# A change to a kernel

A Trainium2 kernel in raw Bass. Each change is traced through the code before it is run; then its result is given, and at the end why.

## The inputs

From the reference program:

~~~python
D_MODEL = 1024
BATCH = 1
SEQ = 256
DEPTH = 2
CHUNK = 64
Q_BLOCK = 128
HEAD_DIM = 64
N_HEADS_TOTAL = D_MODEL // HEAD_DIM
N_HEADS_B = N_HEADS_TOTAL // 4
N_HEADS_A = (N_HEADS_TOTAL - N_HEADS_B) // 2
N_HEADS_C = N_HEADS_TOTAL - N_HEADS_A - N_HEADS_B
DIFF_QK_DIM = HEAD_DIM // 2
DIFF_V_DIM = HEAD_DIM
WIDTH_A = N_HEADS_A * HEAD_DIM
WIDTH_B = N_HEADS_B * DIFF_V_DIM
WIDTH_C = N_HEADS_C * HEAD_DIM
B_QK_WIDTH = N_HEADS_B * 2 * DIFF_QK_DIM
D_MIX = WIDTH_A + WIDTH_B + WIDTH_C
IN_COLS = 3 * WIDTH_A + 2 * B_QK_WIDTH + WIDTH_B + 3 * WIDTH_C
LEFT_CHUNKS = 8
BAND = (LEFT_CHUNKS + 1) * CHUNK
REL_CLIP = 128
D_FF = 2816
NORM_EPS = 1e-6
NEG_INF = -1e30
FFN_RESIDUAL_WEIGHT = 0.5
MEM_LEN = 256
NSA_HEADS = 8
NSA_GROUPS = 2
NSA_HEAD_DIM = 64
CMP_BLOCK = 32
CMP_STRIDE = 16
CMP_HIDDEN = 4 * NSA_HEAD_DIM
SEL_BLOCK = 64
N_SEL = 16
WINDOW = 512
NSA_QBLOCK = 64
FORCE_SCORE = 1e4
GLA_HEADS = 4
GLA_HEAD_DK = 64
GLA_HEAD_DV = 128
GLA_RANK = 16
GLA_TAU = 16.0
def setup_inputs(seed=0):
    out = dict(first_inputs(seed))
    for name, value in second_inputs(seed + 1).items():
        if name != "x":
            out[name + "_2"] = value
    return out
def setup_inputs(seed=0):
    import zlib
    import numpy as np
    out = dict(_drawn_inputs(seed))
    spreads = {}
    factors = {'diff_lambda_q1': 3.687,
     'diff_lambda_k1': 8.0,
     'mem_2': 2.956,
     'ln_mix_2': 8.0,
     'b_merge_2': 8.0,
     'nsa_q_norm_2': 8.0,
     'nsa_k_norm_2': 8.0,
     'cmp_pe_2': 30.772,
     'gla_b_gate_2': 8.0,
     'gla_norm_2': 8.0,
     'mem_norm_2': 8.0,
     'mem_w_kv_2': 2.824,
     'mem_q_norm_2': 8.0,
     'mem_k_norm_2': 8.0,
     'ln_mlp_2': 5.934}
    for name, (base, spread) in spreads.items():
        noise = np.random.default_rng([zlib.crc32(name.encode()), seed]).standard_normal(out[name].shape)
        drawn = base * np.exp(spread * noise) if base else spread * noise
        out[name] = jnp.asarray(drawn.astype(out[name].dtype))
    for name, factor in factors.items():
        out[name] = (out[name] * factor).astype(out[name].dtype)
    return out
~~~

## The kernel

This version passes the check below. Parts that the changes do not touch are left out, as marked.

~~~python
import math
from collections import Counter
from contextlib import ExitStack
from dataclasses import dataclass
from typing import Any
import numpy as np
import concourse.bass as bass
from concourse import mybir
F32 = mybir.dt.float32
F32R = mybir.dt.float32r
BF16 = mybir.dt.bfloat16
I32 = mybir.dt.int32
# ... lines 13 to 15 left out
P = 128
S = 256
MT = S // P
D = 1024
KD = D // P
L = 2
# ... lines 22 to 44 left out
SCORE, TURNED, OUT = (4, 5), 6, 7
SEG = ((0, P), (P, S))
BLOCKS = (0, P, 2 * P)
# ... lines 48 to 54 stand in the diff
    ("strip", 1, 0): "qk:d row:0", ("strip", 1, 1): "S:d0 F:d0 F:d1", ("strip", 1, 3): "take:1 T:d0",
    ("strip", 2, 0): "T:d1", ("strip", 2, 1): "O:d0 O:d1 S:d2 F:d2 F:d3", ("strip", 2, 3): "T:d2 take:2",
    ("strip", 3, 0): "T:d3", ("strip", 3, 1): "O:d2 O:d3 S:k0 log:k0 log:k1 norm:0",
    ("strip", 3, 2): "F:k0 F:k1 norm:1", ("strip", 3, 3): "T:k0 W:k0 norm:2",
# ... lines 59 to 66 left out
def diff_banks(strip):
    idle = 2 - 2 * (strip % 2)
    return (idle, idle + 1), SCORE
def mix1_order():
# ... lines 71 to 74 left out
    for piece in pieces:
# ... lines 76 to 80 left out
        for step in MIX1_STEPS.get(piece, "").split():
            what, at = step.split(":")
# ... lines 83 to 91 left out
Y2_TILE = {2: 0, 1: 4, 0: 8}
BRANCHES = (2, 0, 1)
ROWS2 = {2: (2, 0), 0: (2, 0), 1: (4, 6)}
def mix2_work():
    windows, prep, mem, memory_in, gla, nsa = (
        [(name, i) for i in range(9)] for name in ("windows", "prep", "mem", "memory_in", "gla", "nsa"))
    cmp = [("cmp", k // 4, k % 4) for k in range(8)]
# ... lines 99 to 105 stand in the diff
        "nq": (none, [memory_in[0]], none, [memory_in[1]]),
        "z3": ([prep[0]], none, [prep[1], windows[0], windows[1]], [prep[2]]),
        "mk": (none, [prep[3]], none, [mem[0]]),
        "mq": ([mem[1]], cmp[0:4] + [mem[2]], [mem[3]], [mem[4]]),
# ... lines 110 to 123 stand in the diff
def idle_banks(strip):
    return 2 - 2 * (strip % 2), 3 - 2 * (strip % 2)
# ... lines 126 to 199 left out
def memory(nc, T, stack):
    def sb(name, shape, dtype=F32):
# ... lines 202 to 205 left out
    return Memory(
# ... lines 207 to 211 left out
        y_hi=sb("y_hi", [P, 12, S], F32R),
        y_lo=sb("y_lo", [P, 12, S], F32R),
        big=sb("big", [P, 12904]),
        memkv=sb("memkv", [P, MT, 1024]),
        soft=sb("soft", [P, 2, 2, 512]),
# ... lines 217 to 222 left out
        psum=stack.enter_context(nc.psum_tensor("psum", [P, 8, 512], F32)),
    )
class Views:
    def __init__(self, M):
        big, special, extra, consts, small = M.big, M.special, M.extra, M.consts, M.small
        at = [0]
# ... lines 229 to 232 left out
        self.ident = consts[:, 0:P]
# ... lines 234 to 239 left out
        self.causal = consts[:, 640:896]
# ... lines 241 to 254 left out
        self.scale = self.x_cells[2]
# ... lines 256 to 265 left out
        self.stat = [[cell(8) for _ in range(3)] for _ in range(2)]
# ... lines 267 to 305 left out
        self.gr = tiles(big[:, 4688:5712])
        self.mq = tiles(big[:, 5712:6736])
        self.merge = tiles(big[:, 6736:12880])
# ... lines 309 to 315 left out
        self.gla_z, self.gla_sum = (
            a.rearrange("p (a t) -> p a t", a=2) for a in (big[:, 5712:6224], extra[:, 512:1024]))
        self.decays = [big[:, at:at + 1024].rearrange("p (l t) -> p l t", l=4) for at in (4688, 5712)]
        self.gla_prod = big[:, 0:1280]
        self.att_flat, self.att_off_flat = big[:, 1280:1536], extra[:, 1024:1280]
# ... lines 321 to 326 stand in the diff
        self.mem_rows = tiles(big[:, 10752:12800])
        self.mem_turned = flat(M.memkv).rearrange("p (k t) -> p k t", k=KD)
# ... lines 329 to 333 left out
        self.pc = extra[:, 1312:1568]
        self.pct = extra[:, 1568:1824]
        self.gates = extra[:, 1824:1872].rearrange("p (m c) -> p m c", m=MT)
# ... lines 337 to 367 left out
def sp_program(M, V, sem, landed):
    sp, T = M.nc.sync, M.T
    n = Counter()
    def piece():
        c = n["piece"]
        n["piece"] += 1
        slot, slot_hi = c % RING, c % RING_HI
        if c >= RING:
            sp.wait_ge(sem["used"], c - RING + 1)
        used = slice(0, 2 * half_width(c))
        sp.dma_start(M.raw[:, slot, used], T["stream"][c][:, used]).then_inc(landed[slot], 16)
    def load(target, source, name="par"):
# ... lines 380 to 402 left out
        for target, name in ((V.w2, "w2"), (V.w_gate, "w_gate"), (V.pe_rows, "pe"), (V.b_gate, "b_gate")):
# ... lines 404 to 406 left out
        for target, name in ((V.b_merge, "b_merge"), (V.gain12, "gain12")):
# ... lines 408 to 420 left out
                sp.wait_ge(sem["used"], 1)
# ... lines 422 to 435 left out
    for layer in range(L):
# ... lines 437 to 448 left out
    for layer in range(L):
# ... lines 450 to 466 left out
def half_width(c):
    at = (c - L * PIECES1) % PIECES2 if c >= L * PIECES1 else 0
    z3 = 4 * STRIPS2.index("z3")
    return WIDTH_Z3 if z3 <= at < z3 + 4 else PIECE // 2
def in_mixer(c):
    block, at = divmod(c, PIECES1) if c < L * PIECES1 else divmod(c - L * PIECES1, PIECES2)
# ... lines 473 to 475 left out
def by_halves(c):
    if c < L * PIECES1:
        return c % PIECES1 in (FFN_PIECES + 3, PIECES1 - FFN_PIECES + 3) or c > PIECES1 and c % PIECES1 == 3
    at = (c - L * PIECES1) % PIECES2
    return at in (3, PIECES2 - 8 * MLP_STRIPS - 1, PIECES2 - 8 * MLP_STRIPS + 3)
# ... lines 481 to 493 left out
        slot, slot_hi = c % RING, c % RING_HI
# ... lines 495 to 512 left out
                quarters += 1
                pool.wait_ge(sem["quarter"], quarters)
def pe_program(M, V, sem):
# ... lines 516 to 522 stand in the diff
    def wait_free(bank):
        if free[bank]:
            pe.wait_ge(sem[free[bank][0]], free[bank][1])
# ... lines 526 to 529 left out
    def strip_piece(c, j, a_hi, a_lo, bank, memory=None):
        pe.wait_ge(sem["lo"], c + 1)
        slot, slot_hi = c % RING, c % RING_HI
# ... lines 533 to 541 left out
        t.then_inc(sem["used"], 1)
    def turned_strip_piece(c, j, bank):
        pe.wait_ge(sem["lo"], c + 1)
        slot, slot_hi = c % RING, c % RING_HI
# ... lines 546 to 554 left out
        t.then_inc(sem["used"], 1)
    def rows_tile(c, m, kt, a_hi, a_lo, banks, start, stop, between=lambda: None):
        slot, slot_hi = c % RING, c % RING_HI
# ... lines 558 to 564 left out
    def rows(c, kt, a_hi, a_lo, banks, start, stop=False, second=lambda: None, right=lambda m: None):
# ... lines 566 to 571 left out
                t.then_inc(sem["rows"], 1)
        t.then_inc(sem["used"], 1)
# ... lines 574 to 586 left out
            t.then_inc(sem["used"], 1)
# ... lines 588 to 599 left out
        for pair in pairs:
# ... lines 601 to 617 left out
                    t.then_inc(sem["used"], 1)
# ... lines 619 to 622 left out
        slot, slot_hi = c % RING, c % RING_HI
# ... lines 624 to 656 left out
            t.then_inc(sem["used"], 1)
# ... lines 658 to 676 left out
            t.then_inc(sem["used"], 1)
# ... lines 678 to 681 left out
        for strip in range(2):
# ... lines 683 to 685 left out
    def feed_forward(c, strips, gated, n0, turn_next, begun=False):
# ... lines 687 to 709 left out
        done = halves_before(n0 + strips)
# ... lines 711 to 728 left out
            columns(1, 0, 1).then_inc(sem["used"], 1)
# ... lines 730 to 733 left out
                columns(1, i, 1, i == 3).then_inc(sem["used"], 1)
# ... lines 735 to 746 left out
                t.then_inc(sem["last"], 1)
        return c + 4
    def turn_qk(kind, first=0, end=4):
        for i, (src, col, count, _, _) in list(enumerate(V.qk_jobs(kind, M)))[first:end]:
# ... lines 751 to 758 left out
    def turn_blocks(slot, cols):
        pe.wait_ge(sem["prob"], nxt("prob"))
        wait_free("turned")
        for i, col in enumerate(cols):
            t = pe.transpose(psum[:, TURNED, i * P:i * P + P], soft[:, slot, 0, col:col + P], V.ident)
        t.then_inc(sem["pturn"], 1)
        free["turned"] = ("pt", nxt("taken"))
    def causal_outs(first, v, col, start, at=(0, 1, 2)):
        for i in range(2):
            pe.wait_ge(sem["pt"], nxt("pt"))
# ... lines 769 to 788 left out
    def mix1(layer, c0, turn_next):
# ... lines 790 to 805 left out
            pe.wait_ge(sem["prob"], nxt("prob", MT))
# ... lines 807 to 811 left out
            t.then_inc(sem["pturn"], MT)
# ... lines 813 to 817 left out
                pe.wait_ge(sem["pt"], nxt("pt"))
# ... lines 819 to 853 left out
            t.then_inc(sem["pturn"], 1)
            free["turned"] = ("logw", nxt("logw"))
            nxt("taken")
        def head_outs(kind, u):
            wait_free("out")
            at = VALUE_COL[kind][u // 2]
# ... lines 860 to 862 left out
        for step in mix1_order():
            what = step[0]
            if what == "strip":
                i, j = step[1:]
                strip_now = i
# ... lines 868 to 884 left out
                t.then_inc(sem["row"], 1)
# ... lines 886 to 937 left out
    def mix2(layer, c0, turn_next):
# ... lines 939 to 942 left out
        def evicted(i):
            before = i - 2
            if before < 0:
                return
            name = names[before]
            if name == "merge":
                pe.wait_ge(sem["z_merge"], 6 * layer + before - names.index("merge") + 1)
            else:
                pe.wait_ge(sem["z_" + name], layer + 1)
            if name == "nk":
                pe.wait_ge(sem["nsk"], layer + 1)
# ... lines 954 to 963 left out
        def mem_out(u):
            slot = u % 2
            pe.wait_ge(sem["pt"], nxt("pt"))
# ... lines 967 to 974 left out
        def gla_score(hp, u, strip):
# ... lines 976 to 978 left out
            banks = idle_banks(strip) if part else SCORE
            if part:
                evicted(strip + 1)
                wait_free("idle")
# ... lines 983 to 988 stand in the diff
            for hh, i in order:
                half = slice(64 * hh, 64 * hh + 64)
                if i is None:
                    if not hh:
                        wait_free("turned")
# ... lines 994 to 1013 left out
            if u == 2:
                free["turned"] = ("gread", 4 * n["gread"])
        def gla_out(hp, m):
            pe.wait_ge(sem["gread"], 4 * n["gread"])
# ... lines 1018 to 1023 stand in the diff
                t = pe.matmul(o, V.att[hh], V.gv[:, m, h * P:h * P + P], start=True, stop=not m, skip_group_check=True)
                if m:
# ... lines 1026 to 1029 left out
        def gla_step(i):
            if i == 0:
# ... lines 1032 to 1035 left out
                wait_free("turned")
# ... lines 1037 to 1040 left out
            elif i == 1:
# ... lines 1042 to 1047 left out
                free[0] = ("gabs", layer + 1)
            elif i >= 6:
                pair = i - 6
# ... lines 1051 to 1056 stand in the diff
                        t = pe.transpose(psum[:, SCORE[pair], k * S + m * P:k * S + m * P + P],
                                         V.gqk[:, m, col:col + P], V.ident)
                t.then_inc(sem["gt"], 1)
                free[pair] = ("y2lo", nxt("y2lo"))
        def nsa_step(i):
            h4 = V.hid[0].rearrange("p (k e n) -> p k e n", k=2, e=2)
            if i == 0:
                pe.wait_ge(sem["z_cmp"], layer + 1)
                wait_free("turned")
# ... lines 1066 to 1070 left out
            elif i == 2:
                pe.wait_ge(sem["cdve"], 8 * layer + 3)
                wait_free("turned")
# ... lines 1074 to 1078 left out
            elif i == 4:
                pe.wait_ge(sem["cdve"], 8 * layer + 6)
                wait_free("turned")
# ... lines 1082 to 1094 left out
        def nsa_score(u):
            if u == 0:
                pe.wait_ge(sem["qk"], ready_qk["nsa"])
                pe.wait_ge(sem["cdve"], 8 * layer + 8)
                wait_free(0)
                for m in range(MT):
                    for j in range(4):
                        t = pe.matmul(psum[:, SCORE[0], m * P + 32 * j:m * P + 32 * j + 32],
                                      qT[:, j, m * P:m * P + P], V.kbd, start=True, stop=True, skip_group_check=True)
                t.then_inc(sem["score"], 1)
                free[0] = ("cmin", layer + 1)
# ... lines 1106 to 1121 stand in the diff
            wait_free("out")
            if b == 0:
                pe.wait_ge(sem["cpt"], layer + 1)
                pe.matmul(psum[:, OUT, col:col + S], V.vb[:, j * P:j * P + P], V.pct, start=True, stop=False,
                          skip_group_check=True)
            causal_outs(1, [V.zz[:, :, b * P + 64 * g:b * P + 64 * g + 64] for g in range(2)], col, False)
            if b:
                free["out"] = ("y2lo", nxt("y2lo"))
        for step in mix2_order():
            what = step[0]
            if what == "strip":
                i, j = step[1:]
                name = names[i]
                if j == 0:
                    evicted(i)
                    wait_free("idle")
                    free["idle"] = None
                    strip_now = i
# ... lines 1140 to 1160 left out
            elif what == "windows":
# ... lines 1162 to 1165 left out
                for g in range(2):
                    for m in range(MT):
                        col = ((m * 2 + kv) * 2 + g) * 128
# ... lines 1169 to 1192 left out
            elif what == "gla_unit":
# ... lines 1194 to 1196 left out
                if m < MT:
                    for u in (2 * m, 2 * m + 1):
                        gla_score(hp, u, strip_now)
# ... lines 1200 to 1214 stand in the diff
                if b == 2 and i == 0:
                    wait_free("idle")
                    free["idle"] = None
                    evicted(len(names))
                    second = lambda: evicted(len(names) + 1)
                if b == 0 and i == 0:
                    pe.wait_ge(sem["branch"], 6 * layer + 1)
# ... lines 1222 to 1228 stand in the diff
                rows(piece[step], kt, y_hi, y_lo, ROWS2[b], i == 0, i == 3, second, right)
            elif what == "last_branch":
                kt = Y2_TILE[1] + 2
                pe.wait_ge(sem["y2lo"], 10 * layer + Y2_EVENT[kt + 1])
# ... lines 1233 to 1236 left out
                rows_tile(last_c + 1, 1, kt + 1, y_hi, y_lo, ROWS2[1], False, True,
                          lambda: turned_tile(V.merged, 0, range(2), (0, 1, 2, 3), "merged", 4 * layer)
                          ).then_inc(sem["used"], 1)
# ... lines 1240 to 1251 left out
    for layer in range(L):
# ... lines 1253 to 1260 left out
    for layer in range(L):
# ... lines 1262 to 1266 left out
def act_program(M, V, sem, landed):
    act, psum, T = M.nc.scalar, M.psum, M.T
    y_hi, soft = M.y_hi, M.soft
    n = Counter()
    pturn = {0: None, 1: None}
    def nxt(name, k=1):
        n[name] += k
        return n[name]
# ... lines 1275 to 1277 left out
    def load(target, source, name="par", **how):
# ... lines 1279 to 1281 left out
    def round_piece(c):
# ... lines 1283 to 1285 left out
        slot, slot_hi = c % RING, c % RING_HI
        act.wait_ge(landed[slot], 16 * (c // RING + (slot > 0)))
        if c >= RING_HI:
            act.wait_ge(sem["used"], c - RING_HI + 1)
        used = slice(0, 2 * half_width(c))
# ... lines 1291 to 1298 left out
        act.activation(y, t, ACT.Exp, scale=-0.5).then_inc(sem["guess"], 1)
# ... lines 1300 to 1302 left out
        for pair, bank in enumerate(banks):
# ... lines 1304 to 1335 left out
        own(act.activation(t, ss, ACT.Ln, scale=1.0 / D, bias=V.eps))
        act.activation(y, t, ACT.Exp, scale=-0.5).then_inc(sem["fguess"], 1)
# ... lines 1338 to 1342 left out
        own(act.activation(left, left, ACT.Copy, scale=1.0 / D, bias=EPS))
# ... lines 1344 to 1347 left out
        own(act.activation(t, right, ACT.Ln, scale=1.0 / D, bias=left))
        act.activation(y, t, ACT.Exp, scale=-0.5).then_inc(sem["fguess"], 1)
    def last_rows(c, n_kt, bank, norm, by_halves=False):
# ... lines 1351 to 1367 left out
    def feed_forward(c, strips, gated, n0, rstd, once=None):
# ... lines 1369 to 1379 left out
            act.wait_ge(sem["used"], c + 4)
# ... lines 1381 to 1388 left out
        def turn(c, s):
            bank = 4 if s == n0 else 2
            act.wait_ge(sem["used"], c)
            for g in range(kts // 2):
                kt = (s - n0) % 2 * kts + 2 * g
                act.wait_ge(sem["turned"], s + 1)
                act.activation(flat(y_hi[:, kt:kt + 2, :]), psum[:, bank + g, :], ACT.Copy).then_inc(sem["yhi"], 1)
# ... lines 1396 to 1418 left out
    def turn_qk(kind, first=0, end=4):
        for i, (_, _, count, target, scale) in list(enumerate(V.qk_jobs(kind, M)))[first:end]:
# ... lines 1421 to 1428 stand in the diff
            w = slice(col, col + width)
            act.wait_ge(sem["mn"], done + 1 + i)
            t = act.activation(prob[:, w], prob[:, w], ACT.Exp, scale=-1.0, bias=mn[:, i:i + 1], accum_out=total[:, i:i + 1])
        t.then_inc(sem["exp"], 1)
    def high_part(out, src, done, name, scale=1.0):
        act.wait_ge(sem[done[0]], done[1])
        act.activation(out, src, ACT.Copy, scale=scale).then_inc(sem[name], 1)
    def take(dst, bank, y, done):
        for m in range(MT):
            t = act.activation(dst[:, m, :], psum[:, bank + m, 0:dst.shape[2]], ACT.Copy, scale=y[:, m:m + 1])
        t.then_inc(sem[done], 1)
    def mix1(layer, c0, rstd):
        def stick_logs(u):
# ... lines 1442 to 1444 left out
            if u < 2:
                act.wait_ge(sem["pturn"], pturn[slot])
# ... lines 1447 to 1449 left out
        def diff_exponentials(strip):
            done = nxt("mn", 4 * MT) - 4 * MT
            for head, banks in enumerate(diff_banks(strip)):
                for j in range(2):
                    for m, (at, keys) in enumerate(DIFF_AT):
                        prob, (mn, total) = V.diff_soft[head][m][:, 0, S * j:S * j + keys], V.stat[m][0:2]
                        w = slice(2 * head + j, 2 * head + j + 1)
                        act.wait_ge(sem["mn"], done + 4 * head + (4 if j else 2 * m + 1))
# ... lines 1458 to 1460 left out
        for step in mix1_order():
            what = step[0]
            if what == "strip":
                strip_now = step[1]
# ... lines 1465 to 1471 left out
                act.wait_ge(sem["row"], layer + 1)
# ... lines 1473 to 1477 left out
                act.wait_ge(sem["used"], c0 + 4 * i + 4)
# ... lines 1479 to 1499 left out
                act.activation(w, w, ACT.Exp).then_inc(sem["pt"], 1)
            elif what == "O" and step[1] == "diff":
                nxt("o", MT)
            elif what == "O":
                kind, pair = step[1], step[2] // 2
                kt, col = (0 if kind == "band" else 5) + pair, S * (pair % 2)
# ... lines 1506 to 1517 left out
    def mix2(layer, c0, rstd):
# ... lines 1519 to 1543 left out
        def gla_step(i):
# ... lines 1545 to 1561 left out
            elif i >= 6:
                pair = i - 6
                kts = slice(4 + 2 * pair, 6 + 2 * pair)
                high_part(flat(y_hi[:, kts, :]), psum[:, SCORE[pair], :], ("gt", nxt("gt")), "y2hi", V.gla_gain)
        for step in mix2_order():
# ... lines 1567 to 1593 left out
                    act.wait_ge(sem["used"], piece["strip", i, 3] + 1)
# ... lines 1595 to 1599 left out
                    act.wait_ge(sem["used"], piece["strip", i, 3] + 1)
# ... lines 1601 to 1603 left out
                    act.wait_ge(sem["used"], piece["strip", i, 3] + 1)
# ... lines 1605 to 1621 left out
            elif what == "decay":
                hp, i = step[1:]
                if i in (1, 2):
# ... lines 1625 to 1627 left out
                    act.activation(e, e, ACT.Exp, scale=-1.0 / 16).then_inc(sem["decay"], 1)
            elif what == "nsa":
                i = step[1]
                if i == 1:
                    a = V.hid[1]
                    act.wait_ge(sem["cdve"], 8 * layer + 2)
                    act.activation(a, a, ACT.Exp, scale=-2.0 * math.sqrt(2.0 / math.pi)).then_inc(sem["cact"], 1)
                elif i == 3:
                    rsqrt([a[0:32, :] for a in V.c_cells])
                elif i == 5:
                    act.wait_ge(sem["gclip"], layer + 1)
                    act.activation(V.gates, V.gates, ACT.Exp, scale=-1.0).then_inc(sem["gexp"], 1)
                elif i == 6:
                    turn_qk("nsa", end=2)
# ... lines 1642 to 1659 stand in the diff
                b = step[1]
                if b == 2:
# ... lines 1662 to 1686 left out
        own(act.activation(ss, ss, ACT.Copy, scale=1.0 / D, bias=EPS))
        own(act.activation(t, ss, ACT.Ln))
        own(act.activation(y, t, ACT.Exp, scale=-0.5))
# ... lines 1690 to 1693 left out
        own(act.activation(t, t, ACT.Copy, scale=-0.5, bias=1.5))
# ... lines 1695 to 1697 left out
    def first_stage(gain):
# ... lines 1699 to 1738 left out
        own(act.activation(ss, ss, ACT.Copy, scale=1.0 / D, bias=EPS))
        own(act.activation(t, ss, ACT.Ln))
        own(act.activation(y, t, ACT.Exp, scale=-0.5))
        for m in range(MT):
# ... lines 1743 to 1746 left out
            last = act.activation(y[:, w], y[:, w], ACT.Copy, scale=t[:, w])
# ... lines 1748 to 1750 left out
    for layer in range(L):
# ... lines 1752 to 1761 left out
    for layer in range(L):
# ... lines 1763 to 1768 left out
    for m, w, done in ((0, slice(0, D), 2), (1, slice(0, 512), 3), (1, slice(512, D), 4)):
# ... lines 1770 to 1772 left out
def dve_program(M, V, sem):
    dve, psum, x = M.nc.vector, M.psum, M.x
    y_hi, y_lo, soft = M.y_hi, M.y_lo, M.soft
    n = Counter()
    prob_used = {0: None, 1: None, 2: None, 3: None}
    pt_used = {0: None, 1: None, 2: None, 3: None}
    lb_used = {0: None, 1: None}
    def nxt(name, k=1):
        n[name] += k
        return n[name]
    def wait_used(table, slot):
        if table[slot]:
            dve.wait_ge(sem[table[slot][0]], table[slot][1])
# ... lines 1786 to 1811 left out
        for pair, bank in enumerate(banks):
# ... lines 1813 to 1833 left out
        for pair, bank in enumerate(banks):
# ... lines 1835 to 1865 left out
    def add_norm(gain, bank, by_halves=False):
# ... lines 1867 to 1883 left out
            dve.wait_ge(sem["last"], half + 1)
            dve.tensor_tensor(x[:, 1, w], x[:, 1, w], psum[:, 6 + half, :], ALU.add).then_inc(sem["x"], 1)
    def feed_forward(c, strips, gated, n0, rstd, gain, once=None, last=False):
# ... lines 1887 to 1889 left out
        col = width if gated else 0
# ... lines 1891 to 1899 left out
        def turn(s):
# ... lines 1901 to 1908 left out
            t.then_inc(sem["turned"], 1)
        def low(s):
            bank = 4 if s == n0 else 2
            for g in range(kts // 2):
                kt = (s - n0) % 2 * kts + 2 * g
                dve.wait_ge(sem["yhi"], halves_before(s) + g + 1)
                dve.tensor_tensor(flat(y_lo[:, kt:kt + 2, :]), psum[:, bank + g, :],
                                  f32(flat(y_hi[:, kt:kt + 2, :])), ALU.subtract).then_inc(sem["ylo"], 1)
# ... lines 1917 to 1929 left out
        add_plain(4, 0, ("f", f))
        return c, add_last if last else lambda: add_plain(4, 1, ("used", c))
# ... lines 1932 to 1948 stand in the diff
        for i, (col, width) in enumerate(segments):
            w = slice(col, col + width)
            t = dve.tensor_scalar(prob[:, w], prob[:, w], inverse[:, i:i + 1], gates[i] if gates else 0.0, ALU.mult,
                                  ALU.mult if gates else ALU.add, accum_out=None if gates else V.unused[:, i:i + 1])
        t.then_inc(sem["prob"], 1)
    def take_turned(slot, width):
        dve.wait_ge(sem["pturn"], nxt("pturn"))
        prob_used[slot] = ("pturn", n["pturn"])
        wait_used(pt_used, slot)
        dve.tensor_copy(soft[:, slot, 1, 0:width], psum[:, TURNED, 0:width]).then_inc(sem["pt"], 1)
    def take(dst, bank, y, done):
        for m in range(MT):
            t = dve.tensor_scalar(dst[:, m, :], psum[:, bank + m, 0:dst.shape[2]], y[:, m:m + 1], None, ALU.mult)
        t.then_inc(sem[done], 1)
# ... lines 1963 to 1968 left out
        for bank, target, by, rows_by in ((0, M.qT[:, q, :], factor, rows_), (1, M.kT[:, k, :], 1.0, same)):
# ... lines 1970 to 1972 left out
    def mix1(layer, c0, rstd):
# ... lines 1974 to 1976 left out
        def score(kind, u):
            if kind == "stick":
                n["score"] += 2
            elif kind == "diff":
                dve.wait_ge(sem["score"], nxt("score"))
                for head, banks in enumerate(diff_banks(strip_now)):
                    for m, (at, keys) in enumerate(DIFF_AT):
                        table = V.alibi[:, u + head, (1 - m) * P:(1 - m) * P + keys]
                        wait_used(prob_used, 2 * head + m)
# ... lines 1986 to 1988 left out
                                                     V.stat[m][0][:, 2 * head + j:2 * head + j + 1]).then_inc(sem["mn"], 1)
# ... lines 1990 to 1992 left out
        def finish(kind, u):
# ... lines 1994 to 1996 left out
            elif kind == "diff":
                dve.wait_ge(sem["exp"], nxt("exp"))
                head, bank = u % 2, diff_banks(strip_now)[u % 2][1]
                for m, (at, keys) in enumerate(DIFF_AT):
                    prob = V.diff_soft[head][m][:, 0, 0:keys]
# ... lines 2002 to 2009 left out
                                             ALU.add).then_inc(sem["prob"], 1)
# ... lines 2011 to 2021 left out
                dve.wait_ge(sem["pturn"], nxt("pturn", MT))
# ... lines 2023 to 2027 left out
                                    psum[:, TURNED, at:at + keys]).then_inc(sem["pt"], 1)
# ... lines 2029 to 2032 left out
            dve.wait_ge(sem["pturn"], nxt("pturn"))
# ... lines 2034 to 2038 left out
        def outs(kind, u):
            for slot in range(2):
                pt_used[slot] = ("o", nxt("o"))
            kt, col = (0 if kind == "band" else 5) + u // 2, S * (u // 2 % 2)
# ... lines 2043 to 2062 left out
        for step in mix1_order():
            what = step[0]
            if what == "strip":
                strip_now = step[1]
            elif what == "take" and step[1] in TURNED_STRIPS:
                dve.wait_ge(sem["used"], c0 + 4 * step[1] + 4)
# ... lines 2069 to 2071 left out
                dve.wait_ge(sem["used"], c0 + 4 * i + 4)
# ... lines 2073 to 2101 left out
    def mix2(layer, c0, rstd):
# ... lines 2103 to 2106 left out
        done = {}
# ... lines 2108 to 2156 left out
        def mem_unit(t):
            if t < 4:
                slot, u = t % 2, t
                prob, mn = soft[:, slot, 0, :], V.stat[slot][0]
# ... lines 2161 to 2166 left out
                                      HUGE, ALU.mult, ALU.min, accum_out=mn[:, m:m + 1]).then_inc(sem["mn"], 1)
# ... lines 2168 to 2176 left out
        def gla_step(i):
# ... lines 2178 to 2211 left out
            elif i >= 6:
                pair = i - 6
                kts = slice(4 + 2 * pair, 6 + 2 * pair)
                dve.wait_ge(sem["y2hi"], nxt("y2hi"))
                dve.scalar_tensor_tensor(flat(y_lo[:, kts, :]), psum[:, SCORE[pair], :], V.gla_gain,
                                         f32(flat(y_hi[:, kts, :])), ALU.mult, ALU.subtract).then_inc(sem["y2lo"], 1)
        def decay(hp, i):
# ... lines 2219 to 2237 left out
        def taken(instruction):
# ... lines 2239 to 2261 left out
        def nsa_step(i):
# ... lines 2263 to 2296 left out
            elif i == 4:
# ... lines 2298 to 2304 left out
                dve.tensor_scalar(V.gates, V.zz[:, :, 256:280], -80.0, None, ALU.max).then_inc(sem["gclip"], 1)
# ... lines 2306 to 2309 left out
        def cmp_probs():
            g3 = lambda a, m: a[:, m * P:m * P + P].rearrange("p (h n) -> p h n", n=16)
            tab = lambda a, m: a[:, m, :].unsqueeze(1).broadcast_to((P, 8, 16))
            pc, mn16, sum16, inv16 = V.pc, V.mn16, V.sum16, V.inv16
            all3 = pc.rearrange("p (h n) -> p h n", n=16)
            wide = lambda a: a.unsqueeze(2).broadcast_to((P, 16, 16))
            dve.wait_ge(sem["score"], nxt("score"))
            for m in range(MT):
                t = dve.tensor_tensor(g3(pc, m), g3(psum[:, SCORE[0], :], m), tab(V.cmp_table, m), ALU.add)
            t.then_inc(sem["cmin"], 1)
            dve.wait_ge(sem["cmin"], layer + 1)
            own(dve.tensor_reduce(mn16, all3, AX.X, ALU.min))
            dve.tensor_tensor(all3, all3, wide(mn16), ALU.subtract).then_inc(sem["cshift"], 1)
        def cmp_finish():
            g3 = lambda a, m: a[:, m * P:m * P + P].rearrange("p (h n) -> p h n", n=16)
            tab = lambda a, m: a[:, m, :].unsqueeze(1).broadcast_to((P, 8, 16))
            pc, sum16, inv16 = V.pc, V.sum16, V.inv16
            all3 = pc.rearrange("p (h n) -> p h n", n=16)
            by_m = inv16.rearrange("p (m h) -> p m h", m=MT)
            dve.wait_ge(sem["cexp"], layer + 1)
            for m in range(MT):
                t = dve.tensor_tensor(g3(pc, m), g3(pc, m), tab(V.cmp_valid, m), ALU.mult)
            own(t)
            own(dve.tensor_reduce(sum16, all3, AX.X, ALU.add))
            own(dve.tensor_scalar(sum16, sum16, 1e-30, None, ALU.max))
            own(dve.reciprocal(inv16, sum16))
# ... lines 2336 to 2367 stand in the diff
            bank = ROWS2[b][m]
            branch_rows = flat(psum[:, bank:bank + 2, :])
# ... lines 2370 to 2385 left out
        for step in mix2_order():
            what = step[0]
            if what == "strip":
                strip_now = step[1]
# ... lines 2390 to 2395 left out
            elif what == "take":
                i = step[1]
                name = names[i]
                if name in ("nk", "mv", "z3", "gv"):
                    dve.wait_ge(sem["used"], piece["strip", i, 3] + 1)
# ... lines 2401 to 2425 left out
                elif name == "merge":
                    cols = slice(512 * merges, 512 * merges + 512)
                    merges += 1
                    dve.wait_ge(sem["used"], piece["strip", i, 3] + 1)
# ... lines 2430 to 2433 left out
            elif what == "take_cmp":
                dve.wait_ge(sem["hidden"], layer + 1)
                dve.tensor_copy(V.hid_rows, psum[:, OUT, :]).then_inc(sem["z_cmp"], 1)
# ... lines 2437 to 2450 left out
            elif what == "gla_unit":
                gla_unit(*step[1:], strip_now)
            elif what == "nsa":
# ... lines 2454 to 2460 stand in the diff
                    dve.wait_ge(sem["used"], piece["rows", b, 3] + 1)
                else:
                    dve.wait_ge(sem["rows"], nxt("rows"))
                branch(b, m)
            elif what == "last_branch":
# ... lines 2466 to 2468 left out
                def second_tile():
                    dve.wait_ge(sem["used"], c)
# ... lines 2471 to 2502 left out
    def tables(layer, s):
# ... lines 2504 to 2582 left out
def stream_of(a):
# ... lines 2584 to 2594 left out
    for l in range(L):
        q, kc, vc, ks, vs, kw, vw, g, gq, gk, gv, gr, gl, mq, mg = np.split(a["w_in_2"][l], np.cumsum(sizes)[:-1], 1)
# ... lines 2597 to 2693 left out
~~~

## The check

Each version is built for the chip and then run in the instruction-level simulator with its race detector on. The run must end, and the outputs must be finite and agree with the reference within bounds. A version can fail by a data race, a semaphore race, a deadlock, NaN or inf, wrong values, a read of memory that it has not written, or a refusal by the build. The simulator fills memory that was never written with NaN and refuses most reads of bytes that still belong to an earlier tile. The race detector takes semaphore waits and drains, with what follows from them, as order. Queue order serves between TensorE's matmuls and transposes, except in the row-tile case below; on another engine it does not order a compute instruction's write after an earlier compute instruction's read, whatever the distance. It also counts as data races, when nothing orders them, two engines on one PSUM bank and 32-partition quadrant, reads included; two matmuls from different row tiles of one tiling mode into one bank and quadrant; and two Pool instructions in which different Q7 cores both read or both write the same 16 partitions, the cores being counted from each operand's start partition. A wait on an engine's compute instruction covers its earlier compute instructions. Most reads of SBUF or PSUM bytes last written under another tensor's name are refused, padding included.

## Change 1, to the kernel above

~~~diff
--- before.py
+++ after.py
@@ -48,7 +48,8 @@
 DIFF_AT = ((S, P), (0, S))
 VALUE_COL = {"stick": [768, 896, 2048], "band": [2176, 2304, 2432]}
 BAND_SLOT = (3, 0, 1)
-NSA_UNITS = 17
+NSA_PAIRS = 8
+PAIRS_AHEAD = 2
 Y1_EVENT = {3: 1, 4: 1, 5: 2, 6: 3, 7: 4, 0: 5, 1: 6, 2: 7}
 Y2_EVENT = {0: 1, 1: 2, 2: 3, 3: 4, 8: 5, 9: 6, 10: 7, 11: 8, 4: 9, 5: 9, 6: 10, 7: 10}
 MIX1_STEPS = {
@@ -99,7 +100,9 @@
     mu = [("mem_unit", t) for t in range(6)]
     gu = [[("gla_unit", hp, m) for m in range(MT + 1)] for hp in range(2)]
     decay = [[("decay", hp, i) for i in range(4)] for hp in range(2)]
-    nu = [("nsa_unit", t) for t in range(NSA_UNITS + 2)]
+    cmp_unit = ("nsa_unit", 0)
+    pair = [("nsa_pair", k) for k in range(NSA_PAIRS + PAIRS_AHEAD + 1)]
+    norm = [("nsa_norm", k) for k in range(NSA_PAIRS)]
     none = ()
     return {
         "nk": (none, none, none, none),
@@ -110,14 +113,14 @@
         "mv": ([mem[8], mem[5]], cmp[4:8] + [mem[6]], [("take_cmp",), mem[7]], [mu[0]]),
         "gqk": ([mu[1]], [nsa[0], mu[2]], [mu[3], nsa[1]], [nsa[6], nsa[2]]),
         "gv": ([nsa[7], mu[4], nsa[3]], [gla[0]], [mu[5], nsa[4]], [gla[1], nsa[5]]),
-        ("merge", 0): ([gla[2], nu[0]], [decay[0][0]], [nu[1], decay[0][1]], none),
-        ("merge", 1): ([nu[2], decay[0][2]], [nu[3]], [decay[0][3]], [nu[4]]),
-        ("merge", 2): (none, [nu[5]], [gu[0][0]], [nu[6]]),
-        ("merge", 3): (none, [nu[7]], [gu[0][1]], [nu[8], decay[1][0]]),
-        ("merge", 4): ([gu[0][2], nu[9], decay[1][1]], [nu[10]], [nu[11], decay[1][2]], [nu[12], decay[1][3]]),
-        ("merge", 5): (none, [nu[13]], [gu[1][0]], [nu[14]]),
-        "gr": (none, [nu[15]], [gu[1][1]], [nu[16]]),
-        ("rows", 2): ([nu[17]], [nu[18], gu[1][2]], [gla[3]], [gla[4], gla[5]]),
+        ("merge", 0): ([gla[2], cmp_unit], [decay[0][0]], [pair[0], decay[0][1]], [norm[0]]),
+        ("merge", 1): ([decay[0][2]], [pair[1]], [decay[0][3], norm[1]], [pair[2]]),
+        ("merge", 2): ([norm[2]], none, [gu[0][0]], [pair[3]]),
+        ("merge", 3): ([norm[3]], none, [gu[0][1]], [pair[4], decay[1][0]]),
+        ("merge", 4): ([norm[4], gu[0][2], decay[1][1]], [pair[5]], [norm[5], decay[1][2]], [pair[6], decay[1][3]]),
+        ("merge", 5): ([norm[6]], none, [gu[1][0]], [pair[7]]),
+        "gr": ([norm[7]], none, [gu[1][1]], [pair[8]]),
+        ("rows", 2): ([pair[9]], [gu[1][2]], [pair[10], gla[3]], [gla[4], gla[5]]),
         ("rows", 0): (none, [gla[6]], [gla[7]], none),
         ("rows", 1): (none, none),
     }
@@ -321,6 +324,9 @@
         self.att, self.att_off = [[a[:, 128 * i:128 * i + 128] for i in range(2)]
                                   for a in (self.att_flat, self.att_off_flat)]
         self.merged = self.merge[:, :, 2 * D:3 * D]
+        self.nsa_prob = [[M.soft[:, slot, 0, 0:384] for slot in range(2)],
+                         [big[:, 384 * slot:384 * slot + 384] for slot in range(2)]]
+        self.tails = M.psum[:, SCORE[0]:TURNED + 1, 384:512]
         self.q_buf = M.memkv[:, :, :].rearrange("p m c -> p (m c)").rearrange("p (l t) -> p l t", l=8)
         self.softf = M.soft[:, :, :, :].rearrange("p a b c -> p (a b c)")
         self.head_sq = tiles(self.softf[:, 1024:2048])
@@ -516,7 +522,7 @@
     pe, psum, hi, lo = M.nc.tensor, M.psum, M.hi, M.lo
     h_hi, h_lo, y_hi, y_lo, soft, qT, kT = M.h_hi, M.h_lo, M.y_hi, M.y_lo, M.soft, M.qT, M.kT
     n = Counter()
-    free = {0: None, 1: None, "turned": None, "out": None, "idle": None}
+    free = {0: None, 1: None, "turned": None, "out": None, "idle": None, "tail": None}
     def nxt(name, k=1):
         n[name] += k
         return n[name]
@@ -983,6 +989,7 @@
             else:
                 wait_free(0)
                 wait_free(1)
+                wait_free("tail")
             order = [(hh, i) for i in range(4) for hh in range(2)]
             if u == 2:
                 order = order[:4] + [(0, None)] + order[4:] + [(1, None)]
@@ -1018,6 +1025,7 @@
             if m == 0 and hp == 0:
                 pe.wait_ge(sem["z_gv"], layer + 1)
             wait_free("turned")
+            wait_free("tail")
             for hh in range(2):
                 h = 2 * hp + hh
                 o = psum[:, TURNED, S + hh * P:S + hh * P + P]
@@ -1051,6 +1059,7 @@
                 pe.wait_ge(sem["gscaled"], 2 * layer + pair + 1)
                 wait_free(0)
                 wait_free(1)
+                wait_free("tail")
                 for k in range(2):
                     for m in range(MT):
                         col = (2 * pair + k) * P
@@ -1106,16 +1115,35 @@
                 return
             j, b = (u - 1) // 4, (u - 1) // 2 % 2
             causal_scores(1, qT[:, j, :], kT[:, b, :])
-        def nsa_turn(u):
-            if u == 0:
-                pe.wait_ge(sem["cprob"], layer + 1)
-                wait_free("turned")
-                for m in range(MT):
-                    t = pe.transpose(psum[:, TURNED, m * P:m * P + P], V.pc[:, m * P:m * P + P], V.ident)
-                t.then_inc(sem["cturn"], 1)
-                free["turned"] = ("cpt", layer + 1)
-                return
-            turn_blocks(u % 2, BLOCKS)
+        def cmp_turn():
+            pe.wait_ge(sem["cprob"], layer + 1)
+            wait_free("turned")
+            for m in range(MT):
+                t = pe.transpose(psum[:, TURNED, m * P:m * P + P], V.pc[:, m * P:m * P + P], V.ident)
+            t.then_inc(sem["cturn"], 1)
+            free["turned"] = ("cpt", layer + 1)
+        def turn_pair(k):
+            for slot in (1, 0):
+                prob = V.nsa_prob[k % PAIRS_AHEAD][slot]
+                pe.wait_ge(sem["prob"], nxt("prob"))
+                wait_free("turned" if slot else "tail")
+                for i, col in enumerate(BLOCKS):
+                    target = psum[:, TURNED, i * P:i * P + P] if slot else V.tails[:, i, :]
+                    t = pe.transpose(target, prob[:, col:col + P], V.ident)
+                t.then_inc(sem["pturn"], 1)
+                free["turned" if slot else "tail"] = ("pt", nxt("taken"))
+        def nsa_pair(k):
+            if k > PAIRS_AHEAD:
+                nsa_outs(2 * (k - PAIRS_AHEAD) - 1)
+            if k < NSA_PAIRS:
+                nsa_score(2 * k + 1)
+            else:
+                wait_free(0)
+                wait_free(1)
+            if k == 0:
+                cmp_turn()
+            if 0 <= k - PAIRS_AHEAD < NSA_PAIRS:
+                turn_pair(k - PAIRS_AHEAD)
         def nsa_outs(u):
             j, b = (u - 1) // 4, (u - 1) // 2 % 2
             col = S * (j % 2)
@@ -1200,15 +1228,9 @@
             elif what == "nsa":
                 nsa_step(step[1])
             elif what == "nsa_unit":
-                t = step[1]
-                if t in (0, 1, 3):
-                    nsa_score(t)
-                if t % 2 == 0 and t >= 4:
-                    nsa_outs(t - 3)
-                    if t + 1 < NSA_UNITS:
-                        nsa_score(t + 1)
-                if 0 <= t - 1 < NSA_UNITS:
-                    nsa_turn(t - 1)
+                nsa_score(0)
+            elif what == "nsa_pair":
+                nsa_pair(step[1])
             elif what == "rows":
                 b, i = step[1:]
                 second, right = lambda: None, lambda m: None
@@ -1222,7 +1244,7 @@
                     second = lambda: pe.wait_ge(sem["branch"], 6 * layer + 3)
                     right = lambda m: pe.wait_ge(sem["branch"], 6 * layer + 2 * m + 2)
                 if b == 1 and i == 0:
-                    for bank in (0, 1, "turned", "out"):
+                    for bank in (0, 1, "turned", "out", "tail"):
                         wait_free(bank)
                 kt = Y2_TILE[b] + i
                 pe.wait_ge(sem["y2lo"], 10 * layer + Y2_EVENT[kt])
@@ -1421,8 +1443,8 @@
             act.wait_ge(sem["qkt"], nxt("qkt"))
             act.activation(flat(target), psum[:, SCORE[i % 2], 0:count * S], ACT.Copy,
                            scale=scale).then_inc(sem["qk"], 1)
-    def exponentials(slot, segments):
-        prob = soft[:, slot, 0, :]
+    def exponentials(slot, segments, prob=None):
+        prob = soft[:, slot, 0, :] if prob is None else prob
         mn, total = V.stat[slot][0:2]
         done = nxt("mn", 2) - 2
         for i, (col, width) in enumerate(segments):
@@ -1642,18 +1664,19 @@
                 elif i == 7:
                     turn_qk("nsa", first=2)
             elif what == "nsa_unit":
-                t = step[1]
-                if t == 0:
-                    act.wait_ge(sem["cshift"], layer + 1)
-                    act.activation(V.pc, V.pc, ACT.Exp, scale=-1.0).then_inc(sem["cexp"], 1)
-                elif t % 2 and t < NSA_UNITS:
-                    exponentials(1, SEG)
-                    exponentials(0, SEG)
-                if t % 2 == 0 and t >= 4:
-                    o, j = nxt("o", 2), (t - 3) // 4
-                    if t % 4 == 2:
+                act.wait_ge(sem["cshift"], layer + 1)
+                act.activation(V.pc, V.pc, ACT.Exp, scale=-1.0).then_inc(sem["cexp"], 1)
+            elif what == "nsa_pair":
+                k = step[1]
+                done = k - PAIRS_AHEAD - 1
+                if done >= 0:
+                    o, j = nxt("o", 2), done // 2
+                    if done % 2:
                         col = S * (j % 2)
                         high_part(y_hi[:, Y2_TILE[0] + j, :], psum[:, OUT, col:col + S], ("o", o), "y2hi")
+                if k < NSA_PAIRS:
+                    for slot in (1, 0):
+                        exponentials(slot, SEG, V.nsa_prob[k % PAIRS_AHEAD][slot])
             elif what == "rows":
                 round_piece(piece[step] + AHEAD)
             elif what == "gate":
@@ -1932,17 +1955,20 @@
     def low_part(out, src, high, name_hi, name_lo):
         dve.wait_ge(sem[name_hi], nxt(name_hi))
         dve.tensor_tensor(out, src, f32(high), ALU.subtract).then_inc(sem[name_lo], 1)
-    def minima(slot, tables, segments, scores=None):
-        prob, mn = soft[:, slot, 0, :], V.stat[slot][0]
+    def minima(slot, tables, segments, scores=None, prob=None, used=None):
+        prob, mn = soft[:, slot, 0, :] if prob is None else prob, V.stat[slot][0]
         if not scores:
             dve.wait_ge(sem["score"], nxt("score"))
-        wait_used(prob_used, slot)
+        if used:
+            dve.wait_ge(sem["pturn"], used)
+        else:
+            wait_used(prob_used, slot)
         for i, ((col, width), table) in enumerate(zip(segments, tables)):
             w = slice(col, col + width)
             dve.tensor_tensor_reduce(prob[:, w], scores[i] if scores else psum[:, SCORE[slot], w], table, 1.0, HUGE,
                                      ALU.add, ALU.min, mn[:, i:i + 1]).then_inc(sem["mn"], 1)
-    def normalise(slot, segments, gates):
-        prob = soft[:, slot, 0, :]
+    def normalise(slot, segments, gates, prob=None):
+        prob = soft[:, slot, 0, :] if prob is None else prob
         total, inverse = V.stat[slot][1:3]
         dve.wait_ge(sem["exp"], nxt("exp"))
         own(dve.reciprocal(inverse[:, 0:len(segments)], total[:, 0:len(segments)]))
@@ -2336,32 +2362,32 @@
             own(dve.tensor_tensor(by_m, by_m, V.gates[:, :, 0:8], ALU.mult))
             dve.tensor_tensor(all3, all3, inv16.unsqueeze(2).broadcast_to((P, 16, 16)),
                               ALU.mult).then_inc(sem["cprob"], 1)
-        def nsa_unit(t):
-            if t == 0:
-                cmp_probs()
-            elif t % 2 and t < NSA_UNITS:
-                minima(1, (V.causal[:, P:S], V.causal), SEG)
-            if t % 2 == 0 and t >= 4:
+        def nsa_pair(k):
+            done, turned = k - PAIRS_AHEAD - 1, k - PAIRS_AHEAD
+            if done >= 0:
                 for slot in (1, 0):
                     pt_used[slot] = ("o", nxt("o"))
-                if t % 4 == 2:
-                    j = (t - 3) // 4
-                    col = S * (j % 2)
-                    kt = Y2_TILE[0] + j
-                    low_part(y_lo[:, kt, :], psum[:, OUT, col:col + S], y_hi[:, kt, :], "y2hi", "y2lo")
-            if t == 1:
+            if k < NSA_PAIRS:
+                for slot in (1, 0):
+                    used = n["pturn"] + 2 - slot if turned >= 0 else None
+                    minima(slot, (V.causal[:, P:S], V.causal), SEG, prob=V.nsa_prob[k % PAIRS_AHEAD][slot], used=used)
+            if k == 0:
                 dve.wait_ge(sem["cturn"], layer + 1)
                 dve.tensor_copy(V.pct, psum[:, TURNED, 0:S]).then_inc(sem["cpt"], 1)
-            elif 1 <= t - 1 < NSA_UNITS:
-                take_turned((t - 1) % 2, 384)
-            if t % 2 and t < NSA_UNITS:
-                minima(0, (V.causal[:, P:S], V.causal), SEG)
-            if t == 0:
-                cmp_finish()
-            elif t < NSA_UNITS:
-                j, b, g = (t - 1) // 4, (t - 1) // 2 % 2, (t - 1) % 2
-                at = (1 + b) * 8 + 2 * j + g
-                normalise(t % 2, SEG, [V.gates[:, m, at:at + 1] for m in range(MT)])
+            if 0 <= turned < NSA_PAIRS:
+                take_turned(1, 384)
+                dve.wait_ge(sem["pturn"], nxt("pturn"))
+                prob_used[0] = ("pturn", n["pturn"])
+                wait_used(pt_used, 0)
+                dve.tensor_copy(soft[:, 0, 1, 0:384].rearrange("p (i q) -> p i q", i=3), V.tails).then_inc(sem["pt"], 1)
+            if done >= 0 and done % 2:
+                j = done // 2
+                col, kt = S * (j % 2), Y2_TILE[0] + j
+                low_part(y_lo[:, kt, :], psum[:, OUT, col:col + S], y_hi[:, kt, :], "y2hi", "y2lo")
+        def nsa_norm(k):
+            for slot in (1, 0):
+                at = (1 + k % 2) * 8 + 2 * (k // 2) + 1 - slot
+                normalise(slot, SEG, [V.gates[:, m, at:at + 1] for m in range(MT)], V.nsa_prob[k % PAIRS_AHEAD][slot])
         def branch(b, m):
             g = V.merge[:, m, b * D:b * D + D]
             dve.wait_ge(sem["sigmoid"], 6 * layer + 2 * (2, 0, 1).index(b) + m + 1)
@@ -2454,7 +2480,12 @@
                 nsa_step(step[1])
                 n["qk"] += 2 * (step[1] == 6) + (step[1] == 7)
             elif what == "nsa_unit":
-                nsa_unit(step[1])
+                cmp_probs()
+                cmp_finish()
+            elif what == "nsa_pair":
+                nsa_pair(step[1])
+            elif what == "nsa_norm":
+                nsa_norm(step[1])
             elif what == "branch":
                 b, m = step[1:]
                 if m:
~~~

### Trace

1. The diff, hunk by hunk.
- `NSA_UNITS = 17` becomes `NSA_PAIRS = 8`, `PAIRS_AHEAD = 2`.
- `mix2_work`: `nu` is replaced by `cmp_unit`, `pair[0..10]` and `norm[0..7]`. The merge, gr and rows entries are rescheduled.
- `Views`: `nsa_prob` is the soft slots for even pairs and `big[:, 0:384]`, `big[:, 384:768]` for odd pairs. `tails` is `M.psum[:, SCORE[0]:TURNED + 1, 384:512]`.
- PE: a new `free["tail"]`, waited in `gla_score`, `gla_out`, `gla_step` and rows 1. `nsa_turn` splits into `cmp_turn` and `turn_pair`. `nsa_pair` is new.
- ACT: `exponentials` takes `prob`; the nsa steps go by pair.
- DVE: `minima` takes `prob` and `used` (a `pturn` count), `normalise` takes `prob`, and `nsa_pair` and `nsa_norm` replace `nsa_unit`.

2. Coverage of the schedule. `pair` has 8 + 2 + 1 = 11 entries, 0 to 10. Entries 0 to 4 stand in merge 0 to merge 3 (0 in merge 0; 1 and 2 in merge 1; 3 in merge 2; 4 in merge 3). Entries 5 and 6 stand in merge 4, 7 in merge 5, 8 in gr, and 9 and 10 in rows 2. `norm[0..7]` all appear, each after its pair and before `pair[k + 2]`. Nothing is missing.

3. Are the `tails` shape and operands legal? `SCORE = (4, 5)` and `TURNED = 6`, so the view covers banks 4, 5, 6, columns 384 to 511, shape [128, 3, 128]. Each transpose writes 128 fp32 columns of one bank: i=0 in bank 4, i=1 in bank 5, i=2 in bank 6. The DVE copy reads three runs into a matching `p i q` view of 384 columns. The shapes agree.

4. Do the tails overlap live bytes? Scores are read at `psum[:, SCORE[slot], w]` with `SEG = ((0, P), (P, S))`, which as (col, width) is columns 0:128 and 128:384. The slot-1 turned blocks use columns 0:384 of bank 6. The bytes are disjoint. The banks are shared, so engine ordering per bank has to be examined.

5. Counts. `turn_pair` increments `pturn` twice, slot 1 then slot 0, each after a `prob` wait. DVE increments `n["pturn"]` once in `take_turned(1, 384)` and once in the tail copy. `nsa_norm` goes slot 1 then slot 0 and increments `prob` twice. `nsa_outs(2 * (k - 2) - 1)`: k=3 gives 1, k=10 gives 15; (u-1)//4 gives j 0 to 3. The gate index for k=0, slot 1 is 8 + 0 + 0 = 8, equal to the old unit t=1 (b=0, g=0); slot 0 gives 9, equal to t=2. The counts agree.

6. Deadlock at k=2? PE issues `nsa_score(5)`, then `turn_pair(0)`. DVE issues minima slot 1 with `used = n["pturn"] + 1` and slot 0 with `n["pturn"] + 2`. PE needs `prob` from `norm[0]`, issued earlier on DVE. It also needs the score banks, freed by earlier minima, and "turned", freed by `cpt` at k=0. At k=3 "turned" and "tail" wait for the `pt` increments of k=2, which DVE has issued. No cycle appears.

7. PSUM bank ordering at k=2, middle trip. PE order:
 - scores of pair 2 into banks 5 and 4, incrementing `score`;
 - `for slot in (1, 0)`: slot 1 transposes into bank 6, `t.then_inc(sem["pturn"], 1)`, value N+1;
 - slot 0: `pe.wait_ge(sem["prob"], nxt("prob"))`, `wait_free("tail")`, transposes into `V.tails[:, i, :]` in banks 4, 5, 6, then `pturn` = N+2.
 
 DVE order:
 - `minima(1, ...)`: waits `score`, then `pturn >= N+1` (`n["pturn"] + 2 - slot` with slot 1), then `dve.tensor_tensor_reduce(... psum[:, SCORE[slot], w] ...)`, which reads bank 5;
 - `minima(0, ...)`: waits `pturn >= N+2` and reads bank 4.

 Does anything order minima(1)'s bank-5 reads against the slot-0 transpose into bank 5? From the DVE side, N+1 is reached when the slot 1 transposes finish, before the slot 0 ones. From the PE side, the `prob` value comes from `norm[0]`, two pairs back. "tail" is None or an earlier `pt`. `turn_pair` has no wait on this pair's `mn`: `wait_free(0)` and `wait_free(1)` are called here only for k ≥ 8. So the transpose into `V.tails[:, 1, :]` (bank 5, all 128 partitions) and the DVE read of bank 5 columns 0:384 are unordered. The Trainium skill's page "PSUM — Partial Sum Buffer" says a collision goes by bank and quadrant, disjoint columns included. This does not close.

8. Could `free[1]` or the scores supply that order? The waits before scoring concern earlier reads. The `score` increment orders DVE after the score matmuls only. TensorE queue order concerns TensorE alone. The gap stays, and it recurs for k = 2 to 7. At k=0 and k=1 no tail is written, so the first occurrence is `pair[2]` in merge 1.

9. Bank 4 and bank 6. Minima(0) waits for N+2, so its bank-4 read follows the tails. `take_turned(1, 384)` reads bank 6 and comes after minima(0) on DVE, hence after N+2. The next scores reach banks 4 and 5 while the previous tail copy may still be reading them. PE's `nsa_score` has no visible wait on "tail"; where no GLA score unit stands between two pairs, `wait_free(0)` and `wait_free(1)` rest on the earlier minima, which precede the tail copy on DVE. For k ≥ 4, `nsa_outs(2k - 5)` runs before the score and its `pt` waits belong to the pair whose tail was copied at step k-1, since pair k-3 is turned at k-1. That also holds at k=3: `nsa_outs(1)` uses pair 0, copied at k=2, and `causal_outs` waits `pt` for i in range(2). This one closes.

10. `big[:, 0:768]` against `self.gla_prod = big[:, 0:1280]`. Pair 1 is scored in merge 1, normalised there, and transposed only in `pair[3]`, merge 2 quarter 3. `gu[0][0]` stands in merge 2 quarter 2, inside that lifetime. If the GLA unit writes `gla_prod`, pair 1's probabilities are destroyed. The size, 1280 = 8·128 + 2·128, fits the blocks of `gla_score`. The lines that write `gla_prod` are left out, so this stays a strong suspicion only. It would occur later than step 7.

11. Weighing. Step 7 rests wholly on printed lines and has no ordering edge in either direction; it is met at `pair[2]` of the first mix2 layer. Step 10 would be met later, as wrong values or another race. The forecast is a data race: a PSUM bank conflict on bank 5 between the tail transpose of slot 0 and the slot-1 minima.

Verdict before the run: it fails with a data race (chance of passing: 7 in 100).

### Result

The version failed with a data race.

~~~text
PsumBankConflict: PSUM bank conflict (core 0): DVE READ(psum) and the earlier PE WRITE(psum) both use PSUM bank 5, partitions 0-31, and nothing orders them: the earlier instruction is PE instruction #5305 and engine DVE is only synchronized with PE instructions through #5303.
Prior Instruction I-9579 :  PE Matmult out=[dt.float32@psum_set+2944:[[4096, 128], [1, 128]]] in=[dt.float32@consts_set:[[1072, 128], [1, 128]], dt.float32@soft_set+128:[[2048, 128], [1, 128]]] start_tensor_calc=True stop_tensor_calc=True is_transpose=True tile_size=(128, 128) tile_position=(0, 0) 
Current Instruction I-19846 : DVE TENSOR_TENSOR_REDUCE_ADD_MIN wait:S[s_pturn]>=45 out=[dt.float32@soft_set+1024:[[2048, 128], [1, 128]], dt.float32@small_set+49:[[512, 128], [1, 1]]] in=[dt.float32@psum_set+2560:[[4096, 128], [1, 128]], dt.float32@consts_set+816:[[1072, 128], [1, 128]], 300000000000000000000000000000000000000, 1] isa_opcode=174 verify=True op_name=TENSOR_TENSOR_REDUCE_ADD_MIN rd1_en=True subdim=0 shape=CustomDveShape.TTSS imm2=0.0 row=2 perf_max=0 stateful=False 
~~~

## Trying a fix

Step 7 found it: DVE's TENSOR_TENSOR_REDUCE_ADD_MIN waits s_pturn>=45, the slot-1 count, while PE #5305, the slot-0 tail transpose, writes bank 5; DVE knows only #5303. The same slip stands at take_turned(1, 384) for k = 8 and 9, on bank 6. Both need the pair's second count.

~~~diff
--- before.py
+++ after.py
@@ -2370,5 +2370,5 @@
             if k < NSA_PAIRS:
                 for slot in (1, 0):
-                    used = n["pturn"] + 2 - slot if turned >= 0 else None
+                    used = n["pturn"] + 2 if turned >= 0 else None
                     minima(slot, (V.causal[:, P:S], V.causal), SEG, prob=V.nsa_prob[k % PAIRS_AHEAD][slot], used=used)
             if k == 0:
@@ -2376,4 +2376,5 @@
                 dve.tensor_copy(V.pct, psum[:, TURNED, 0:S]).then_inc(sem["cpt"], 1)
             if 0 <= turned < NSA_PAIRS:
+                dve.wait_ge(sem["pturn"], n["pturn"] + 2)
                 take_turned(1, 384)
                 dve.wait_ge(sem["pturn"], nxt("pturn"))
~~~

Both DVE reads now follow every tail transpose of the pair. PE reaches the second pturn from earlier prob and pt increments, so the longer waits close no cycle, and no count changes. The remaining risk is step 10: nsa_prob's odd buffers lie in gla_prod, which a GLA unit likely writes while a pair is still waiting to be turned. That could show as wrong values or a race, so failure is somewhat likelier than success. Chance of passing: 40 in 100.

The patched version passed the check.

The run confirms that both waits together build and pass; it was not on a chip. The patch cures the fault: at k = 2 to 9 every printed DVE read of the tail banks in `nsa_pair` now follows the second `pturn` of the pair turned there, and at k = 0 and 1 no tail is written. It gives up overlap of slot 1's minima with slot 0's transposes. The new wait at `take_turned` matters only at k = 8 and 9, and no run tested it alone. The forecast's "likely writes" guessed at left-out lines.

## Why change 1 failed

The deciding rule, from the check and the Trainium skill's page "PSUM — Partial Sum Buffer", is that two engines may not share a bank and quadrant unordered, even at disjoint columns. In the earlier kernel `turn_blocks` wrote only `TURNED`, so DVE's score reads in banks 4 and 5 met no transpose from it.

A chip could be harmed: by the PSUM page an overlap raises `PSUM_COLLISION` and colliding reads mostly return wrong data (not run).

The trace in hindsight. The verdict was right, and step 7 decided it. Step 9 has a gap: it puts `take_turned(1, 384)` after minima(0), but at k = 8 and 9 DVE runs no minima, so the bank-6 read followed only N+1. The failing run stopped before that point. Step 11 says that step 7 rests wholly on printed lines, but the body of `causal_scores`, from which step 7 takes PE's score order, is left out; the message bears step 7 out.

Step 10's suspected harm did not appear: the patched version keeps both the schedule and `big[:, 0:768]`, and its outputs agree with the reference. Which lines write `gla_prod`, and when, is still left out; step 11's "would be met later" was too firm for a suspicion. Step 9's order of scores after the tail copy holds in the patched run.

To carry over. When a change puts a new access into spare columns of PSUM banks whose other columns another engine reads or writes, check order per bank and quadrant for each access. A wait on an earlier transpose does not cover the later one.
